# Strassen-Winograd weight products: product order, output placement, a DMA-side weight sum, and full-depth use in the output and FFN projections

A Trainium2 kernel in Tile, reviewed for correctness before it was run.

## The reference

~~~python
import math
import jax, jax.numpy as jnp
from jax import lax
import numpy as np
D_MODEL = 2048
BATCH = 1
SEQ = 256
DEPTH = 1
N_MEM = 256
MIX_W = D_MODEL // 2
GLA_HEADS = 4
GLA_DV = MIX_W // GLA_HEADS
GLA_DK = GLA_DV // 2
GLA_RANK = 16
GLA_TAU = 16.0
GLA_CHUNK = 64
SB_HEADS = 8
SB_DH = MIX_W // SB_HEADS
SB_BLOCK = 128
MEM_HEADS = 4
MEM_DH = MIX_W // MEM_HEADS
N_BRANCH = 3
D_FF = int(math.ceil(8 * D_MODEL / 3 / 256) * 256)
EPS = 1e-6
SPLIT_SIZES = [
    GLA_HEADS * GLA_DK,
    GLA_HEADS * GLA_DK,
    GLA_HEADS * GLA_DV,
    GLA_HEADS * GLA_DV,
    GLA_RANK,
    SB_HEADS * SB_DH,
    SB_HEADS * SB_DH,
    SB_HEADS * SB_DH,
    MEM_HEADS * MEM_DH,
    N_BRANCH * D_MODEL,
]
IN_W = int(sum(SPLIT_SIZES))
SPLIT_POINTS = [int(p) for p in np.cumsum(SPLIT_SIZES)[:-1]]
kernel_name = "hybrid_gla_stickbreaking_memxattn_gated"
def rmsnorm(x, g):
    xf = x.astype(jnp.float32)
    y = xf * lax.rsqrt(jnp.mean(xf * xf, axis=-1, keepdims=True) + EPS)
    return (y * g.astype(jnp.float32)).astype(x.dtype)
def gla_mixer(q, k, v, log_a):
    B, T, H, dk = q.shape
    dv = v.shape[-1]
    N = T // GLA_CHUNK
    def chunk(a):
        return a.astype(jnp.float32).reshape(B, N, GLA_CHUNK, H, a.shape[-1]).transpose(0, 3, 1, 2, 4)
    qc = chunk(q) * (dk ** -0.5)
    kc, vc, gc = chunk(k), chunk(v), chunk(log_a)
    b = jnp.cumsum(gc, axis=3)
    b_last = b[:, :, :, -1:, :]
    q_e = qc * jnp.exp(b)
    k_e = kc * jnp.exp(-b)
    k_d = kc * jnp.exp(b_last - b)
    decay = jnp.exp(b_last[:, :, :, 0, :])
    causal = jnp.tril(jnp.ones((GLA_CHUNK, GLA_CHUNK), dtype=bool))
    s = jnp.where(causal, jnp.einsum('bhncd,bhnsd->bhncs', q_e, k_e), 0.0)
    o_intra = jnp.einsum('bhncs,bhnsv->bhncv', s, vc)
    def step(S, inp):
        qe, kd, vv, dec = inp
        o = jnp.einsum('bhcd,bhdv->bhcv', qe, S)
        S = S * dec[..., :, None] + jnp.einsum('bhcd,bhcv->bhdv', kd, vv)
        return S, o
    xs = (jnp.moveaxis(q_e, 2, 0), jnp.moveaxis(k_d, 2, 0), jnp.moveaxis(vc, 2, 0), jnp.moveaxis(decay, 2, 0))
    S0 = jnp.zeros((B, H, dk, dv), jnp.float32)
    _, o_inter = lax.scan(step, S0, xs)
    o = o_intra + jnp.moveaxis(o_inter, 0, 2)
    return o.transpose(0, 2, 3, 1, 4).reshape(B, T, H, dv)
def stick_breaking_mixer(q, k, v):
    B, T, H, d = q.shape
    NB = T // SB_BLOCK
    scale = d ** -0.5
    qt = q.transpose(0, 2, 1, 3)
    kt = k.transpose(0, 2, 1, 3)
    vt = v.transpose(0, 2, 1, 3)
    idx = jnp.arange(SB_BLOCK)
    later = (idx[:, None] > idx[None, :]).astype(jnp.float32)
    outs = []
    for i in range(NB):
        L = (i + 1) * SB_BLOCK
        qi = qt[:, :, i * SB_BLOCK:L]
        kb = kt[:, :, :L]
        vb = vt[:, :, :L]
        z = jnp.einsum('bhqd,bhkd->bhqk', qi, kb).astype(jnp.float32) * scale
        mask = jnp.arange(L)[None, :] < (i * SB_BLOCK + idx)[:, None]
        l = jnp.where(mask, jax.nn.log_sigmoid(-z), 0.0).reshape(B, H, SB_BLOCK, i + 1, SB_BLOCK)
        within = jnp.einsum('bhqnj,js->bhqns', l, later)
        tot = jnp.sum(l, axis=-1)
        after = lax.cumsum(tot, axis=3, reverse=True) - tot
        rest = (within + after[..., None]).reshape(B, H, SB_BLOCK, L)
        A = jnp.where(mask, jnp.exp(jax.nn.log_sigmoid(z) + rest), 0.0)
        outs.append(jnp.einsum('bhqk,bhkd->bhqd', A.astype(vb.dtype), vb))
    out = jnp.concatenate(outs, axis=2)
    return out.transpose(0, 2, 1, 3).reshape(B, T, H * d)
def memory_mixer(q, mem_k, mem_v):
    B, T, H, d = q.shape
    s = jnp.einsum('bthd,bmhd->bhtm', q, mem_k).astype(jnp.float32) * (d ** -0.5)
    p = jax.nn.softmax(s, axis=-1)
    o = jnp.einsum('bhtm,bmhd->bthd', p.astype(mem_v.dtype), mem_v)
    return o.reshape(B, T, H * d)
def setup_inputs(seed: int = 0) -> dict:
    key = jax.random.key(seed)
    ks = jax.random.split(key, 24)
    L, D = DEPTH, D_MODEL
    def w(k, shape, fan_in):
        return jax.random.normal(k, shape, jnp.float32) * (fan_in ** -0.5)
    def gain(k, shape):
        return 1.0 + 0.02 * jax.random.normal(k, shape, jnp.float32)
    return {
        "x": jax.random.normal(ks[0], (BATCH, SEQ, D), jnp.float32),
        "mem": jax.random.normal(ks[1], (BATCH, N_MEM, D), jnp.float32),
        "attn_norm": gain(ks[2], (L, D)),
        "w_in": w(ks[3], (L, D, IN_W), D),
        "gla_w_a2": w(ks[4], (L, GLA_RANK, GLA_HEADS * GLA_DK), GLA_RANK),
        "gla_b_a": 0.1 * jax.random.normal(ks[5], (L, GLA_HEADS * GLA_DK), jnp.float32),
        "gla_out_norm": gain(ks[6], (L, GLA_DV)),
        "w_br_gla": w(ks[7], (L, GLA_HEADS * GLA_DV, D), GLA_HEADS * GLA_DV),
        "sb_q_norm": gain(ks[8], (L, SB_DH)),
        "sb_k_norm": gain(ks[9], (L, SB_DH)),
        "w_br_sb": w(ks[10], (L, SB_HEADS * SB_DH, D), SB_HEADS * SB_DH),
        "mem_norm": gain(ks[11], (L, D)),
        "w_mem_kv": w(ks[12], (L, D, 2 * MEM_HEADS * MEM_DH), D),
        "mem_q_norm": gain(ks[13], (L, MEM_DH)),
        "mem_k_norm": gain(ks[14], (L, MEM_DH)),
        "w_br_mem": w(ks[15], (L, MEM_HEADS * MEM_DH, D), MEM_HEADS * MEM_DH),
        "w_o": w(ks[16], (L, D, D), D),
        "ffn_norm": gain(ks[17], (L, D)),
        "w_gate_up": w(ks[18], (L, D, 2 * D_FF), D),
        "w_down": w(ks[19], (L, D_FF, D), D_FF),
    }
def reference(x, mem, attn_norm, w_in, gla_w_a2, gla_b_a, gla_out_norm, w_br_gla,
              sb_q_norm, sb_k_norm, w_br_sb, mem_norm, w_mem_kv, mem_q_norm, mem_k_norm,
              w_br_mem, w_o, ffn_norm, w_gate_up, w_down):
    B, T, D = x.shape
    M = mem.shape[1]
    for l in range(DEPTH):
        h = rmsnorm(x, attn_norm[l])
        proj = h @ w_in[l]
        (gq, gk, gv, gr, ga1, sq, sk, sv, mq, gates) = jnp.split(proj, SPLIT_POINTS, axis=-1)
        log_a = jax.nn.log_sigmoid((ga1 @ gla_w_a2[l] + gla_b_a[l]).astype(jnp.float32)) / GLA_TAU
        o_gla = gla_mixer(gq.reshape(B, T, GLA_HEADS, GLA_DK), gk.reshape(B, T, GLA_HEADS, GLA_DK),
                          gv.reshape(B, T, GLA_HEADS, GLA_DV), log_a.reshape(B, T, GLA_HEADS, GLA_DK))
        o_gla = rmsnorm(o_gla, gla_out_norm[l]).reshape(B, T, GLA_HEADS * GLA_DV).astype(x.dtype)
        y_gla = (o_gla * jax.nn.silu(gr)) @ w_br_gla[l]
        q_sb = rmsnorm(sq.reshape(B, T, SB_HEADS, SB_DH), sb_q_norm[l])
        k_sb = rmsnorm(sk.reshape(B, T, SB_HEADS, SB_DH), sb_k_norm[l])
        y_sb = stick_breaking_mixer(q_sb, k_sb, sv.reshape(B, T, SB_HEADS, SB_DH)) @ w_br_sb[l]
        mem_kv = rmsnorm(mem, mem_norm[l]) @ w_mem_kv[l]
        m_k, m_v = jnp.split(mem_kv, 2, axis=-1)
        m_k = rmsnorm(m_k.reshape(B, M, MEM_HEADS, MEM_DH), mem_k_norm[l])
        m_v = m_v.reshape(B, M, MEM_HEADS, MEM_DH)
        q_m = rmsnorm(mq.reshape(B, T, MEM_HEADS, MEM_DH), mem_q_norm[l])
        y_mem = memory_mixer(q_m, m_k, m_v) @ w_br_mem[l]
        g = jax.nn.sigmoid(gates.reshape(B, T, N_BRANCH, D))
        merged = g[:, :, 0] * y_gla + g[:, :, 1] * y_sb + g[:, :, 2] * y_mem
        x = x + merged @ w_o[l]
        h2 = rmsnorm(x, ffn_norm[l])
        gate, up = jnp.split(h2 @ w_gate_up[l], 2, axis=-1)
        x = x + (jax.nn.silu(gate) * up) @ w_down[l]
    return x
_drawn_inputs = setup_inputs
def setup_inputs(seed=0):
    import zlib
    import numpy as np
    out = dict(_drawn_inputs(seed))
    spreads = {}
    factors = {'attn_norm': 3.408,
     'gla_b_a': 4.056,
     'gla_out_norm': 8.0,
     'sb_q_norm': 29.378,
     'sb_k_norm': 25.3,
     'mem_norm': 8.0,
     'mem_q_norm': 8.0,
     'mem_k_norm': 8.0,
     'ffn_norm': 12.112}
    for name, (base, spread) in spreads.items():
        noise = np.random.default_rng([zlib.crc32(name.encode()), seed]).standard_normal(out[name].shape)
        drawn = base * np.exp(spread * noise) if base else spread * noise
        out[name] = __import__('jax').numpy.asarray(drawn.astype(out[name].dtype))
    for name, factor in factors.items():
        out[name] = (out[name] * factor).astype(out[name].dtype)
    return out
~~~

## The kernel before

This version passed the check below.

~~~python
from contextlib import ExitStack
import numpy as np
import concourse.bass as bass
import concourse.tile as tile
from concourse import mybir
from concourse._compat import with_exitstack
F32 = mybir.dt.float32
F32R = mybir.dt.float32r
I32 = mybir.dt.int32
AF = mybir.ActivationFunctionType
ALU = mybir.AluOpType
AX = mybir.AxisListType
P = 128
T = 256
D = 2048
KD = D // P
NB = 512
KG = 4
MIX = 1024
GH, GDK, GDV, GR, GC = 4, 128, 256, 16, 64
SH, SD = 8, 128
MH, MD = 4, 256
FF = 5632
EPS = 1e-6
TAU = 16.0
SP = KG
PAD = 96
A_GA = 3072
O_GQ, O_GK, O_GV, O_GR, O_SQ = 0, 512, 1024, 2048, 3072
O_SK, O_SV, O_MQ, O_G = O_SQ + MIX, O_SQ + 2 * MIX, O_SQ + 3 * MIX, O_SQ + 4 * MIX
VECS = {
    "mem_norm": 16,
    "attn_norm": 16,
    "ffn_norm": 16,
    "mem_k_norm": 2,
    "mem_q_norm": 2,
    "gla_out_norm": 2,
    "sb_q_norm": 1,
    "sb_k_norm": 1,
}
C_ID, C_STRICT, C_CAUSAL = 0, P, 2 * P
C_R = 3 * P
R_LATER, R_ONES, R_TRI, R_REST, R_IND = (P * i for i in range(5))
R_W = R_IND + 2
C_W = C_R + R_W
def constants():
    i, j = np.arange(P)[:, None], np.arange(P)[None, :]
    same = (i // GC) == (j // GC)
    blocks = [
        i == j,
        i < j,
        (i <= j) & same,
        i > j,
        np.ones((P, P), bool),
        (i <= j) & same,
        (i > j) & same,
        (i // GC) == np.arange(P // GC)[None, :],
    ]
    scale = [1, 1, 1, 1, 1, 1 / TAU, 1 / TAU, 1 / TAU]
    return np.concatenate([b.astype(np.float32) * np.float32(s) for b, s in zip(blocks, scale)], 1)
@with_exitstack
def trunk(ctx: ExitStack, tc: tile.TileContext, a, out):
    nc = tc.nc
    PS = bass.MemoryType.PSUM
    dve, act, pe = nc.vector, nc.scalar, nc.tensor
    const = ctx.enter_context(tc.tile_pool(name="const", bufs=1))
    IT = 2 * NB
    dram = ctx.enter_context(tc.tile_pool(name="dram", bufs=1, space=bass.MemoryType.DRAM))
    free_raw, splits, turn = [], [], [0]
    def widen(name, raw, w):
        pool = ctx.enter_context(tc.tile_pool(name=name, bufs=1, side="right", reuse_waits="tile"))
        free_raw.extend([(pool, raw)] * raw)
        splits.extend([(pool, w)] * w)
    pad = ctx.enter_context(tc.tile_pool(name="pad", bufs=1, side="right"))
    pad.tile([P, PAD], F32, name="pad")
    widen("ring1", 3, 4)
    small = ctx.enter_context(tc.tile_pool(name="small", bufs=2))
    main = ctx.enter_context(tc.tile_pool(name="main", bufs=1))
    xpool = ctx.enter_context(tc.tile_pool(name="xpool", bufs=1))
    ps = ctx.enter_context(tc.tile_pool(name="ps", bufs=4, space=PS))
    def acc():
        return ps.tile([P, NB], F32, tag="acc", name="acc", bufs=4)
    def tmp():
        return ps.tile([P, NB], F32, tag="tmp", name="tmp", bufs=4)
    background = []
    def step():
        while background:
            try:
                return next(background[0])
            except StopIteration:
                background.pop(0)
    def flush():
        while background:
            step()
    def pipelined(stages, n, gap):
        for r in range(n + gap * (len(stages) - 1)):
            for i in reversed(range(len(stages))):
                j = r - gap * i
                if 0 <= j < n:
                    stages[i](j)
                    yield
    def split(hi, lo, src, scale=None):
        if scale is None:
            act.copy(hi, src)
            dve.tensor_tensor(lo, src, hi.bitcast(F32), op=ALU.subtract)
        else:
            act.activation(hi, src, AF.Copy, scale=scale)
            dve.scalar_tensor_tensor(lo, src, scale, hi.bitcast(F32), op0=ALU.mult, op1=ALU.subtract)
    def rsqrt_mean(ss, n, width):
        m = small.tile([P, width], F32, name="rs_m", bufs=4)
        dve.tensor_scalar(m[:], ss, 1.0 / n, EPS, op0=ALU.mult, op1=ALU.add)
        h = small.tile([P, width], I32, name="rs_h", bufs=4)
        dve.tensor_scalar(h[:], m[:].bitcast(I32), 1, None, op0=ALU.logical_shift_right)
        yi = small.tile([P, width], I32, name="rs_i", bufs=4)
        dve.tensor_scalar(yi[:], h[:], float(0x5F3759DF), -1.0, op0=ALU.subtract, op1=ALU.mult)
        y = yi[:].bitcast(F32)
        for k in range(4):
            t = small.tile([P, width], F32, name="rs_t", bufs=4)
            dve.scalar_tensor_tensor(t[:], y, -0.5, y, op0=ALU.mult, op1=ALU.mult)
            dve.tensor_tensor(t[:], t[:], m[:], op=ALU.mult)
            yn = small.tile([P, width], F32, name=f"rs_y{k}", bufs=4)
            dve.scalar_tensor_tensor(yn[:], t[:], 1.5, y, op0=ALU.add, op1=ALU.mult)
            y = yn[:]
        return y
    def loads():
        slot = free_raw.pop(0)
        buf = slot[0].tile([P, KG, NB], F32, tag="raw", name="raw", bufs=slot[1])
        return buf, lambda: free_raw.append(slot)
    def parts():
        turn[0] += 1
        pool, n = splits[turn[0] % len(splits)]
        return [pool.tile([P, IT], F32R, tag=f"w{x}", name=f"w{x}", bufs=n) for x in "hl"]
    def piece():
        return kit.tile([P, NB], F32, tag="cv", name="cv", bufs=8)
    def gemm(xs, w, c0, row0=0, first=(), load=nc.sync.dma_start):
        o = [acc() for _ in range(2)]
        nk = len(xs)
        sizes = list(first)
        sizes += [min(KG, nk - k) for k in range(sum(sizes), nk, KG)]
        k0 = 0
        for n in sizes:
            xp = [x() if callable(x) else x for x in xs[k0 : k0 + n]]
            raw, done = loads()
            r0 = row0 + k0
            load(raw[:, :n], w[c0 // NB, :, r0 : r0 + n])
            for g in range(0, n, 2):
                m = min(2, n - g)
                wh, wl = (x[:].rearrange("p (k n) -> p k n", k=2) for x in parts())
                split(wh[:, :m], wl[:, :m], raw[:, g : g + m])
                if g + m == n:
                    done()
                for t in range(2):
                    s = slice(t * P, (t + 1) * P)
                    for j in range(m):
                        xh, xl = xp[g + j]
                        k = k0 + g + j
                        pe.matmul(o[t][:], xh[:, s], wh[:, j], start=k == 0, stop=False)
                        pe.matmul(o[t][:], xh[:, s], wl[:, j], start=False, stop=False)
                        pe.matmul(o[t][:], xl[:, s], wh[:, j], start=False, stop=k == nk - 1)
                step()
            k0 += n
        return o
    def sgemm(xs, forms, w, blks, p, row0=0, late=False):
        nk = len(xs)
        o = {(t, j): acc() for t in range(2) for j in range(2)}
        x0, x1 = tmp(), tmp()
        c, q, loaded, begun = {}, {}, {}, set()
        def load(j, k):
            raw, done = loads()
            n = min(KG, nk - k)
            nc.sync.dma_start(raw[:, :n], w[blks[j], :, row0 + k : row0 + k + n])
            return raw, done
        def mm(dst, xp, wh, wl, last):
            xh, xl = xp
            pe.matmul(dst[:], xh, wh, start=id(dst) not in begun, stop=False, skip_group_check=True)
            begun.add(id(dst))
            pe.matmul(dst[:], xh, wl, start=False, stop=False, skip_group_check=True)
            pe.matmul(dst[:], xl, wh, start=False, stop=last, skip_group_check=True)
        def half(raw, g):
            wh, wl = (x[:].rearrange("p (k n) -> p k n", k=2) for x in parts())
            split(wh, wl, raw[:, g : g + 2])
            return wh, wl
        def prod(dst, left, b, last, *sums):
            for g in range(0, p, 2):
                for to, of in sums:
                    x, y = (q[i][0][:, g : g + 2] for i in (to, of))
                    dve.tensor_tensor(x, x, y, op=ALU.add)
                wh, wl = half(q[b][0], g)
                for i in range(2):
                    mm(dst, left[g + i], wh[:, i], wl[:, i], last and g + i == p - 1)
                step()
        def single(h, t):
            return [[x[:, t * P : (t + 1) * P] for x in xs[h * SP + i]] for i in range(SP)]
        def formed(f):
            return [[x[:, f, i] for x in forms] for i in range(SP)]
        def put(at, *src):
            if late:
                c[at] = piece()
                dst = c[at][:]
            else:
                dst = o[at][:]
                begun.add(id(o[at]))
            if len(src) == 1:
                act.copy(dst, src[0][:])
            else:
                dve.tensor_tensor(dst, src[0][:], src[1][:], op=ALU.subtract)
        def fetch(i, j, k):
            q[i] = load(j, k)
            loaded.update({(j, k + g): (q[i][0], g, None) for g in range(p, SP, 2)})
        def p1():
            fetch(21, 0, SP)
            prod(x0, single(1, 0), 21, False)
            put((0, 0), x0)
        def p2(last):
            fetch(11, 0, 0)
            prod(o[0, 0], single(0, 0), 11, last)
        def p3(last):
            if 12 not in q:
                fetch(12, 1, 0)
            prod(o[0, 1], formed(0), 12, last)
        def q4(last):
            prod(o[1, 0], single(0, 1), 11, last, (11, 21))
        def p5():
            fetch(22, 1, SP)
            prod(x1, formed(1), 21, True, (21, 22))
            c["p5"] = piece()
            act.copy(c["p5"][:], x1[:])
        def p6():
            if 12 not in q:
                fetch(12, 1, 0)
            prod(x0, formed(2), 21, False, (22, 12), (21, 12))
            put((0, 1), c["p5"], x0)
        def p7():
            prod(x0, formed(3), 22, True)
            put((1, 0), x0)
            put((1, 1), c["p5"], x0)
        def rest(j, k, last):
            if (j, k) not in loaded:
                raw, done = load(j, k)
                loaded.update({(j, k + g): (raw, g, done if g or k + 2 == nk else None) for g in (0, 2)})
            raw, g, done = loaded[j, k]
            wh, wl = half(raw, g)
            if done:
                done()
            for t in range(2):
                for i in range(2):
                    xp = [x[:, t * P : (t + 1) * P] for x in xs[k + i]]
                    mm(o[t, j], xp, wh[:, i], wl[:, i], (t, j) in last and i == 1)
            step()
        r0, r1 = ([(rest, j, k) for k in range(2 * SP, nk, 2)] for j in range(2))
        l21, l22, l11, l12 = (
            [(rest, j, k + g) for g in range(p, SP, 2)] for j, k in ((0, SP), (1, SP), (0, 0), (1, 0))
        )
        a, b, e, f, g, h, i = ((x,) for x in (p1, p2, p3, q4, p5, p6, p7))
        if late:
            seq = [a, *l21, b, *l11, *r0[:2], *r1[:2], g, *l22, e, *l12, *r0[2:3], h, *r0[3:], i, f, *r1[2:]]
        else:
            seq = [a, g, h, b, i, e, *l22, *l12, f, *l21, *l11, *r0, *r1]
        uses = {21: [a, g, h, f, *l21], 22: [g, h, i, *l22], 11: [b, f, *l11], 12: [h, e, *l12]}
        into = {p2: [(0, 0)], p3: [(0, 1)], q4: [(1, 0)]}
        todo = [into.get(x[0], [(t, x[1]) for t in range(2)] if len(x) > 1 else []) for x in seq]
        gone = []
        for n, (what, *args) in enumerate(seq):
            left = {at for later in todo[n + 1 :] for at in later}
            last = [at for at in todo[n] if at not in left]
            what(*args, *([last] if args else [bool(last)] if what in into else []))
            for x, by in uses.items():
                if (what, *args) in by and not any(y in by for y in seq[n + 1 :]):
                    q[x][1]()
            for j in range(2):
                if j not in gone and (p7,) not in seq[n + 1 :] and not {(0, j), (1, j)} & left:
                    gone.append(j)
                    def result(t, j=j):
                        if late:
                            dve.tensor_tensor(c[t, j][:], o[t, j][:], c[t, j][:], op=ALU.add)
                            return c[t, j][:]
                        return o[t, j][:]
                    yield j, result
    def make_forms(parts, place):
        def add(dst, a, b, op=ALU.add):
            dve.tensor_tensor(dst, a, b, op=op)
        def make():
            a = {}
            for k in range(2):
                for i in range(2):
                    at = piece()
                    a[i, k] = at[:].rearrange("p (k t) -> p k t", k=SP)
                    n = 0
                    for h, l in parts:
                        m = h.shape[1]
                        lo, hi = max(k * SP, n), min((k + 1) * SP, n + m)
                        if lo < hi:
                            add(
                                a[i, k][:, lo - k * SP : hi - k * SP],
                                *(x[:, lo - n : hi - n, i * P : (i + 1) * P].bitcast(F32) for x in (h, l)),
                            )
                        n += m
                yield
            a11, a12, a21, a22 = a[0, 0], a[0, 1], a[1, 0], a[1, 1]
            add(a21, a22, a21, ALU.subtract)
            add(a22, a12, a22, ALU.subtract)
            add(a12, a21, a12, ALU.subtract)
            add(a11, a11, a12)
            yield
            for f, s in enumerate((a11, a21, a12, a22)):
                split(place[0][:, f], place[1][:, f], s)
                if f % 2:
                    yield
        background.append(make())
        return place
    def transpose(dst, src):
        pe.transpose(dst, src, ident)
    def load_T(tiles, src, gain, stage):
        have, at = set(), []
        for h, l in tiles:
            at += [(h[:, k], l[:, k]) for k in range(h.shape[1])]
        def chunk(k):
            if k not in have:
                g, G = (k, 1) if k < 2 else (k // 2 * 2, 2)
                have.update(range(g, g + G))
                r = stage.tile([P, 2, T], F32, name="xraw", tag="xraw", bufs=6)
                (nc.scalar if g == 0 and src is a["memT"] else nc.sync).dma_start(
                    r[:, :G], src[g * P : (g + G) * P, :].rearrange("(g p) t -> p g t", p=P)
                )
                if g == 0 and src is a["memT"]:
                    first()
                for j in range(G):
                    split(*at[g + j], r[:, j], gain[:, g + j : g + j + 1])
            return at[k]
        return [lambda k=k: chunk(k) for k in range(KD)]
    def token_rstd(name, src, r, n):
        ss = const.tile([P, 2], F32, name=f"{name}_ss")
        for t in range(2):
            raw, done = loads()
            x = raw[:].rearrange("p g n -> p (g n)")
            nc.sync.dma_start(x, src[t * P : (t + 1) * P, :])
            act.activation(x, x, AF.Square, accum_out=ss[:, t : t + 1])
            done()
            yield
        y = rsqrt_mean(ss[:], D, 2)
        dve.tensor_copy(r[:], y)
        dve.tensor_scalar(n[:], y, -1.0, None, op0=ALU.mult)
    def evac(dst, o, rstd):
        for t in range(2):
            act.activation(dst[:, t], o[t][:], AF.Copy, scale=rstd[:, t : t + 1])
    def project(dst, xs, w, c0, rstd):
        for n in range(0, MIX, NB):
            evac(dst[:, :, n : n + NB], gemm(xs, w, c0 + n), rstd)
    def normed_T(dst, src, heads, dim, gain, scratch):
        ss = small.tile([P, 2, heads], F32, name="hn_ss")
        for t in range(2):
            for n in range(0, MIX, NB):
                sq = scratch()
                act.activation(sq[:], src[:, t, n : n + NB], AF.Square)
                dve.tensor_reduce(
                    ss[:, t, n // dim : (n + NB) // dim],
                    sq[:].rearrange("p (h d) -> p h d", d=dim),
                    axis=AX.X,
                    op=ALU.add,
                )
            yield
        y = rsqrt_mean(ss[:].rearrange("p t h -> p (t h)"), dim, 2 * heads)
        for t in range(2):
            v = src[:, t].rearrange("p (h d) -> p h d", h=heads)
            dve.tensor_tensor(
                v, v, y[:, t * heads : (t + 1) * heads].unsqueeze(2).to_broadcast([P, heads, dim]), op=ALU.mult
            )
            yield
        yield
        e = dim // P
        for c in range(0, 8, 2 * e):
            for q in range(e):
                p = tmp()
                for i in range(2):
                    ch = c + q + i * e
                    for t in range(2):
                        transpose(p[:, i * T + t * P : i * T + (t + 1) * P], src[:, t, ch * P : (ch + 1) * P])
                d = dst[:, c + q : c + q + e + 1 : e, :]
                dve.tensor_scalar(
                    d, p[:].rearrange("p (c t) -> p c t", c=2), gain[:, q : q + 1], None, op0=ALU.mult
                )
                yield
    w_in, w_kv = a["w_in"], a["w_mem_kv"]
    vecs = const.tile([P, sum(VECS.values())], F32, name="vecs")
    def first():
        nc.scalar.dma_start(vecs[:], a["vecs"])
        act.preload_act_table_set("natural_log_exp_and_others")
    gain, i = {}, 0
    for n, cols in VECS.items():
        gain[n] = vecs[:, i : i + cols]
        i += cols
    g_mem, g_attn, g_ffn = gain["mem_norm"], gain["attn_norm"], gain["ffn_norm"]
    g_mk, g_mq, g_sk = gain["mem_k_norm"], gain["mem_q_norm"], gain["sb_k_norm"]
    g_gla = gain["gla_out_norm"]
    opool = tc.alloc_tile_pool(name="opool", bufs=2)
    sec = tc.alloc_tile_pool(name="sec", bufs=1)
    def section(name, tag):
        return sec.tile([P, 2, MIX], F32, tag=tag, name=name)
    def pair(name):
        t = main.tile([P, 2, 2, MIX], F32, tag="resid", name=name)
        return t[:, 0], t[:, 1]
    def chunks(t):
        return t.rearrange("p a b -> p (a b)").rearrange("p (c t) -> p c t", c=8)
    mk, mkT = section("mk", "a"), chunks(section("mkT", "b")[:])
    mv, mqT = pair("mv_mqT")
    mqT = chunks(mqT)
    mempool = tc.alloc_tile_pool(name="mempool", bufs=2)
    zeros = mempool.tile([P, NB], mybir.dt.bfloat16, name="zeros", bufs=1)
    dve.memset(zeros[:], 0.0)
    idle = tmp()
    for _ in range(8):
        pe.matmul(idle[:], zeros[:, :P], zeros[:], start=True, stop=True)
    def outT():
        return [opool.tile([P, 8, T], F32R, tag=f"o{x}", name=f"o{x}") for x in "hl"]
    mems = load_T([outT(), outT()], a["memT"], g_mem, mempool)
    cst = const.tile([P, C_R], F32, name="cst")
    cr = const.tile([P, R_W], F32R, name="cr")
    r_mem, nr_mem, r_x, nr_x = (const.tile([P, 2], F32, name=n) for n in ("r_mem", "nr_mem", "r_x", "nr_x"))
    def load_consts():
        raw, done = loads()
        r = raw[:].rearrange("p g n -> p (g n)")
        nc.sync.dma_start(r[:, :C_W], a["consts"])
        act.copy(cst[:], r[:, :C_R])
        act.copy(cr[:], r[:, C_R:C_W])
        done()
        yield
    o = gemm(mems, w_kv, 0, first=(1, 1, 2))
    ident = cst[:, C_ID : C_ID + P]
    strict = cst[:, C_STRICT : C_STRICT + P]
    causal = cst[:, C_CAUSAL : C_CAUSAL + P]
    xtiles = [xpool.tile([P, KD, T], F32R, name=f"xT{x}", tag=f"xT{x}") for x in "hl"]
    xs = load_T([xtiles], a["xT"], g_attn, mempool)
    ind = cr[:, R_IND : R_IND + 2]
    later, ones, tri, rest = (cr[:, i : i + P] for i in (R_LATER, R_ONES, R_TRI, R_REST))
    g_sqs = const.tile([P, 1], F32, name="g_sqs")
    dve.tensor_scalar(g_sqs[:], gain["sb_q_norm"], SD**-0.5, None, op0=ALU.mult)
    background += [token_rstd("mem", a["mem"], r_mem, nr_mem), load_consts()]
    o1 = gemm(mems, w_kv, NB)
    flush()
    evac(mk[:, :, :NB], o, r_mem)
    evac(mk[:, :, NB:], o1, r_mem)
    def load_x():
        for k in range(0, KD, 2):
            xs[k]()
            yield
    background.append(normed_T(mkT, mk, MH, MD, g_mk, lambda: mempool.tile([P, NB], F32, name="hn_sq", tag="hn")))
    background.append(load_x())
    background.append(token_rstd("x", a["x"], r_x, nr_x))
    project(mv, mems, w_kv, MIX, r_mem)
    flush()
    xs = [x() for x in xs]
    mempool.release()
    att = tc.alloc_tile_pool(name="att", bufs=2)
    def ring(tag, bufs, dtype=F32):
        return att.tile([P, NB], dtype, tag=tag, name=tag, bufs=bufs)
    def ra():
        return ring("ra", 4)
    def rb():
        return ring("rb", 2)
    def rc():
        return ring("rc", 2, F32R)
    def rd():
        return ring("rd", 2, F32R)
    o_mem = outT()
    m_pr, m_prT = {}, {}
    def m_scores(h):
        s = tmp()
        sv = s[:].rearrange("p (t m) -> p t m", t=2)
        for t in range(2):
            for e in range(2):
                c = 2 * h + e
                pe.matmul(sv[:, t], mqT[:, c, t * P : (t + 1) * P], mkT[:, c, :], start=e == 0, stop=e == 1)
        mx = small.tile([P, 2], F32, name="mx")
        dve.tensor_reduce(mx[:], sv, axis=AX.X, op=ALU.max)
        dve.tensor_scalar(mx[:], mx[:], -(MD**-0.5), None, op0=ALU.mult)
        m_pr[h] = pr = ra()[:].rearrange("p (a b) -> p a b", a=2)
        sm = small.tile([P, 2], F32, name="sm")
        for t in range(2):
            act.activation(
                pr[:, t], sv[:, t], AF.Exp, bias=mx[:, t : t + 1], scale=MD**-0.5, accum_out=sm[:, t : t + 1]
            )
        dve.reciprocal(sm[:], sm[:])
        for t in range(2):
            dve.tensor_scalar(pr[:, t], pr[:, t], sm[:, t : t + 1], None, op0=ALU.mult)
    def m_turn(h):
        pr = m_pr.pop(h)
        pt = tmp()
        for m in range(2):
            for t in range(2):
                transpose(pt[:, m * T + t * P : m * T + (t + 1) * P], pr[:, t, m * P : (m + 1) * P])
        m_prT[h] = prT = rb()[:].rearrange("p (a b) -> p a b", a=2)
        act.copy(prT.rearrange("p m t -> p (m t)"), pt[:])
    def m_out(h):
        prT = m_prT.pop(h)
        o = tmp()
        for e in range(2):
            for m in range(2):
                pe.matmul(
                    o[:, e * T : (e + 1) * T],
                    mv[:, m, h * MD + e * P : h * MD + (e + 1) * P],
                    prT[:, m],
                    start=m == 0,
                    stop=m == 1,
                )
        split(*(x[:, 2 * h : 2 * h + 2].rearrange("p c t -> p (c t)") for x in o_mem), o[:])
    mq = section("mq", "d")
    project(mq, xs, w_in, O_MQ, r_x)
    background.append(normed_T(mqT, mq, MH, MD, g_mq, ra))
    background.append(pipelined((m_scores, m_turn, m_out), MH, 1))
    sq = section("sq", "a")
    project(sq, xs, w_in, O_SQ, r_x)
    sk = section("sk", "d")
    sqT = None
    evac(sk[:, :, :NB], gemm(xs, w_in, O_SK), r_x)
    flush()
    skT, sv_ = pair("skT_sv")
    skT = chunks(skT)
    sqT = chunks(section("sqT", "b")[:])
    background.append(normed_T(sqT, sq, SH, SD, g_sqs, ra))
    evac(sk[:, :, NB:], gemm(xs, w_in, O_SK + NB), r_x)
    background.append(normed_T(skT, sk, SH, SD, g_sk, ra))
    project(sv_, xs, w_in, O_SV, r_x)
    o_sb = outT()
    W = 3 * P
    def diagonal(x):
        return x[:, :W].rearrange("p (b q) -> p b q", b=3)[:, 0:3:2, :]
    strict2 = strict.unsqueeze(1).to_broadcast([P, 2, P])
    s_l, s_n = {}, {}
    def s_scores(h):
        z = tmp()
        pe.matmul(z[:, 0:T], skT[:, h, 0:P], sqT[:, h, :], start=True, stop=True)
        pe.matmul(z[:, T:W], skT[:, h, P:T], sqT[:, h, P:T], start=True, stop=True)
        s_l[h] = ls = ra()
        act.activation(ls[:, :W], z[:, :W], AF.Abs)
        act.activation(ls[:, :W], ls[:, :W], AF.Exp, scale=-1.0)
        act.activation(ls[:, :W], ls[:, :W], AF.Ln, bias=1.0)
        nl = rb()
        dve.scalar_tensor_tensor(nl[:, :W], z[:, :W], 0.0, ls[:, :W], op0=ALU.max, op1=ALU.add)
        dve.scalar_tensor_tensor(ls[:, :W], z[:, :W], 0.0, ls[:, :W], op0=ALU.min, op1=ALU.subtract)
        dve.tensor_tensor(diagonal(nl), diagonal(nl), strict2, op=ALU.mult)
        s_n[h] = nh, nlo = rc(), rd()
        split(nh[:, :W], nlo[:, :W], nl[:, :W])
    def s_rest(h):
        ls = s_l[h]
        r = tmp()
        for i, n in enumerate(s_n.pop(h)):
            pe.matmul(r[:, :W], later, n[:, :W], start=i == 0, stop=False)
            pe.matmul(r[:, P:T], ones, n[:, T:W], start=False, stop=i == 1)
        dve.tensor_tensor(ls[:, :W], ls[:, :W], r[:, :W], op=ALU.subtract)
        act.activation(ls[:, :W], ls[:, :W], AF.Exp)
        dve.tensor_tensor(diagonal(ls), diagonal(ls), strict2, op=ALU.mult)
    def s_out(h):
        ls = s_l.pop(h)
        o = tmp()
        pe.matmul(o[:, 0:T], sv_[:, 0, h * SD : (h + 1) * SD], ls[:, 0:T], start=True, stop=False)
        pe.matmul(o[:, P:T], sv_[:, 1, h * SD : (h + 1) * SD], ls[:, T:W], start=False, stop=True)
        split(o_sb[0][:, h], o_sb[1][:, h], o[:, :T])
    flush()
    background.append(pipelined((s_scores, s_rest, s_out), SH, 1))
    gqk, gv = section("gqk", "a"), section("gv", "d")
    project(gqk, xs, w_in, O_GQ, r_x)
    project(gv, xs, w_in, O_GV, r_x)
    a2 = att.tile([GR, 512], F32, name="a2", bufs=1)
    nc.scalar.dma_start(a2[:], a["gla_w_a2"])
    ba = att.tile([P, 512], F32, name="ba", bufs=1)
    nc.scalar.dma_start(ba[:], a["gla_b_a"])
    raw, done = loads()
    raw = raw[:].rearrange("p g n -> p (g n)").rearrange("p (k n) -> p k n", k=KD)
    nc.sync.dma_start(raw, a["w_ga"])
    p = tmp()
    for k0 in range(0, KD, 8):
        hi, lo = (x[:].rearrange("p (k n) -> p k n", k=8) for x in parts())
        split(hi, lo, raw[:, k0 : k0 + 8])
        if k0 == 8:
            done()
        for j in range(8):
            xh, xl = xs[k0 + j]
            pe.matmul(p[:, :T], hi[:, j], xh, start=k0 + j == 0, stop=False)
            pe.matmul(p[:, :T], hi[:, j], xl, start=False, stop=False)
            pe.matmul(p[:, :T], lo[:, j], xh, start=False, stop=k0 + j == KD - 1)
    gaT = att.tile([GR, T], F32, name="gaT", bufs=1)
    dve.tensor_copy(gaT[:], p[:GR, :T])
    flush()
    def sigmoid(dst, o, t, table):
        if table:
            act.activation(dst, o, AF.Sigmoid, scale=r_x[:, t : t + 1])
        else:
            act.activation(dst, o, AF.Exp, scale=nr_x[:, t : t + 1])
            dve.tensor_scalar(dst, dst, 3e38, None, op0=ALU.min)
            act.activation(dst, dst, AF.Ln, bias=1.0)
            act.activation(dst, dst, AF.Exp, scale=-1.0)
    def gate():
        return att.tile([P, NB], F32, tag="sg", name="sg", bufs=2)[:]
    S = [att.tile([P, GDV], F32, name=f"S{h}", bufs=1) for h in range(GH)]
    o_gla, g_og = [], []
    causal4 = causal.bitcast(I32).unsqueeze(1).to_broadcast([P, GH, P])
    gr = section("gr", "b")
    def gla():
        for t in range(2):
            u = tmp()
            pe.matmul(u[:], gaT[:, t * P : (t + 1) * P], a2[:], start=True, stop=True)
            ls = ra()
            dve.scalar_tensor_tensor(ls[:], u[:], r_x[:, t : t + 1], ba[:], op0=ALU.mult, op1=ALU.add)
            e = rb()
            act.activation(e[:], ls[:], AF.Abs)
            act.activation(e[:], e[:], AF.Exp, scale=-1.0)
            act.activation(e[:], e[:], AF.Ln, bias=1.0)
            dve.scalar_tensor_tensor(ls[:], ls[:], 0.0, e[:], op0=ALU.min, op1=ALU.subtract)
            lh, ll = rc(), rd()
            split(lh[:], ll[:], ls[:])
            yield
            yield
            yield
            b, bl, dc = tmp(), tmp(), tmp()
            for dst, w in ((b, tri), (bl, rest)):
                pe.matmul(dst[:], w, lh[:], start=True, stop=False)
                pe.matmul(dst[:], w, ll[:], start=False, stop=True)
            for h in range(GH):
                for i, l in enumerate((lh, ll)):
                    pe.matmul(
                        dc[:, 2 * h : 2 * h + 2], l[:, h * GDK : (h + 1) * GDK], ind, start=i == 0, stop=i == 1
                    )
            qe, ke, kd = ra(), ra(), ra()
            act.activation(qe[:], b[:], AF.Exp)
            act.activation(ke[:], b[:], AF.Exp, scale=-1.0)
            act.activation(kd[:], bl[:], AF.Exp)
            dec = small.tile([P, 2 * GH], F32, name="g_dec")
            act.activation(dec[:], dc[:, : 2 * GH], AF.Exp)
            dve.scalar_tensor_tensor(qe[:], gqk[:, t, :512], GDK**-0.5, qe[:], op0=ALU.mult, op1=ALU.mult)
            dve.tensor_tensor(ke[:], gqk[:, t, 512:], ke[:], op=ALU.mult)
            dve.tensor_tensor(kd[:], gqk[:, t, 512:], kd[:], op=ALU.mult)
            yield
            yield
            turned = []
            for src in (qe, ke):
                p = tmp()
                for h in range(GH):
                    transpose(p[:, h * P : (h + 1) * P], src[:, h * GDK : (h + 1) * GDK])
                turned.append(rb()[:].rearrange("p (h t) -> p h t", h=GH))
                dve.tensor_copy(turned[-1].rearrange("p h t -> p (h t)"), p[:])
                yield
            qeT, keT = turned
            yield
            p = tmp()
            for h in range(GH):
                pe.matmul(p[:, h * P : (h + 1) * P], keT[:, h], qeT[:, h], start=True, stop=True)
            sT = ra()[:].rearrange("p (h t) -> p h t", h=GH)
            nc.gpsimd.memset(sT, 0.0)
            dve.copy_predicated(sT, causal4, p[:].rearrange("p (h t) -> p h t", h=GH))
            yield
            yield
            og = opool.tile([P, GH, GDV], F32, name="g_og", tag="g_og")
            ss = small.tile([P, GH], F32, name="g_ss")
            o = [tmp(), tmp()]
            ov = [o[h // 2][:, h % 2 * GDV : (h % 2 + 1) * GDV] for h in range(GH)]
            vh = [gv[:, t, h * GDV : (h + 1) * GDV] for h in range(GH)]
            for c in range(2):
                s = slice(c * GC, (c + 1) * GC)
                for h in range(GH):
                    if c == 0:
                        pe.matmul(ov[h], sT[:, h], vh[h], start=h % 2 == 0, stop=False, skip_group_check=True)
                    if (t, c) != (0, 0):
                        pe.matmul(ov[h][s], qeT[:, h, s], S[h][:], start=False, stop=c == 1, skip_group_check=True)
                if (t, c) != (1, 1):
                    d = [tmp(), tmp()]
                    for h in range(GH):
                        dh = d[h // 2][:, h % 2 * GDV : (h % 2 + 1) * GDV]
                        pe.matmul(dh, kd[s, h * GDK : (h + 1) * GDK], vh[h][s], start=True, stop=True)
                        if (t, c) == (0, 0):
                            dve.tensor_copy(S[h][:], dh)
                        else:
                            f = dec[:, 2 * h + c : 2 * h + c + 1]
                            dve.scalar_tensor_tensor(S[h][:], S[h][:], f, dh, op0=ALU.mult, op1=ALU.add)
                    yield
                    yield
            for h in range(GH):
                act.activation(og[:, h], ov[h], AF.Square, accum_out=ss[:, h : h + 1])
                dve.tensor_copy(og[:, h], ov[h])
            y = rsqrt_mean(ss[:], GDV, GH)
            yield
            dve.tensor_tensor(og[:], og[:], y.unsqueeze(2).to_broadcast([P, GH, GDV]), op=ALU.mult)
            yield
            ogf = og[:].rearrange("p h d -> p (h d)")
            dve.tensor_tensor(ogf, ogf, gr[:, t], op=ALU.mult)
            yield
            g_og.append(ogf)
    def gla_T():
        o_gla.extend(outT())
        for t, ogf in enumerate(g_og):
            for c in range(0, 8, 4):
                for e_ in range(2):
                    p = tmp()
                    for q in range(2):
                        ch = c + e_ + 2 * q
                        transpose(p[:, q * P : (q + 1) * P], ogf[:, ch * P : (ch + 1) * P])
                    split(
                        *(x[:, c + e_ : c + e_ + 3 : 2, t * P : (t + 1) * P] for x in o_gla),
                        p[:, :T].rearrange("p (c t) -> p c t", c=2),
                        g_gla[:, e_ : e_ + 1],
                    )
                    yield
    for n in range(0, MIX, NB):
        o = gemm(xs, w_in, O_GR + n)
        if n == 0:
            background.append(gla())
        for t in range(2):
            sg = gate()
            sigmoid(sg, o[t][:], t, False)
            v = gr[:, t, n : n + NB]
            act.activation(v, o[t][:], AF.Copy, scale=r_x[:, t : t + 1])
            dve.tensor_tensor(v, v, sg, op=ALU.mult)
    def to_chunks(src, n, hi, lo, gain):
        yield
        for c in range(0, 4, 2):
            p = tmp()
            for q in range(2):
                for t in range(2):
                    i = n + (c + q) * P
                    transpose(p[:, q * T + t * P : q * T + (t + 1) * P], src[t][:, i : i + P])
            if gain is None:
                split(*(x[:, c : c + 2].rearrange("p c t -> p (c t)") for x in (hi, lo)), p[:])
            else:
                for q in range(2):
                    i = n // P + c + q
                    split(hi[:, c + q], lo[:, c + q], p[:, q * T : (q + 1) * T], gain[:, i : i + 1])
            yield
    merged = main.tile([P, 2, D], F32, name="merged", tag="resid")
    def merge(g, y, n, first):
        for t in range(2):
            m = merged[:, t, n : n + NB]
            if first:
                dve.tensor_tensor(m, y[t][:], g[t], op=ALU.mult)
            else:
                dve.tensor_tensor(g[t], y[t][:], g[t], op=ALU.mult)
                dve.tensor_tensor(m, m, g[t], op=ALU.add)
    def pairs(t):
        return [(t[0][:, k], t[1][:, k]) for k in range(8)]
    xo = pairs(o_mem)
    for n in range(0, D, NB):
        g = gemm(xs, w_in, O_G + n)
        sg = [gate() for _ in range(2)]
        for t in range(2):
            sigmoid(sg[t], g[t][:], t, False)
        merge(sg, gemm(xo, a["w_br_mem"], n), n, True)
    flush()
    att.release()
    sec.release()
    widen("ring2", 2, 1)
    kit = mrg = tc.alloc_tile_pool(name="mrg", bufs=1, reuse_waits="tile")
    def form_tiles(name):
        return [kit.tile([P, 4, SP, P], F32R, name=f"{name}{x}", bufs=1) for x in "hl"]
    sx = make_forms([xtiles], form_tiles("sx"))
    background.append(gla_T())
    tm, later_on = [], []
    for b, w_br in ((1, "w_br_sb"), (0, "w_br_gla")):
        if b == 0:
            flush()
        xo = pairs((o_gla, o_sb)[b])
        for n0 in range(0, D, 2 * NB):
            gs = []
            k = (b * D + n0) // NB
            for _, result in sgemm(xs, sx, a["w_gate"], (k, k + 1), 4, late=b == 1 and n0 == 0):
                gs.append([piece()[:] for t in range(2)])
                for t in range(2):
                    act.activation(gs[-1][t], result(t), AF.Sigmoid, scale=r_x[:, t : t + 1])
            if b == 0 and n0 > 0:
                sm_ = make_forms(tm[:1], form_tiles("sx"))
            for n, g in zip((n0, n0 + NB), gs):
                merge(g, gemm(xo, a[w_br], n), n, False)
                if b == 0:
                    if n == n0:
                        tm.append(outT())
                    part = [x[:, n // NB % 2 * 4 : n // NB % 2 * 4 + 4] for x in tm[-1]]
                    (background if len(tm) == 1 else later_on).append(
                        to_chunks([merged[:, t] for t in range(2)], n, *part, None)
                    )
    background += later_on
    ms = pairs(tm[0]) + pairs(tm[1])
    hh = xpool.tile([P, KD, T], F32R, name="hh", tag="xTh")
    hl = xpool.tile([P, KD, T], F32R, name="hl", tag="xTl")
    x2 = None
    x2d = dram.tile([P, 2, D], F32, name="x2d")
    ss = small.tile([P, 2, 4], F32, name="x2_ss", bufs=1)
    for n0 in range(0, D, 2 * NB):
        xr = []
        for n in (n0, n0 + NB):
            xr.append(opool.tile([P, 2, NB], F32, name="xr", tag="g_og"))
            nc.sync.dma_start(xr[-1][:], a["x"][:, n : n + NB].rearrange("(t p) n -> p t n", p=P))
        for j, result in sgemm(ms, sm_, a["w_o"], (n0 // NB, n0 // NB + 1), 2, late=n0 == 0):
            if x2 is None:
                x2 = main.tile([P, 2, D], F32, name="x2", tag="resid")
            n = n0 + j * NB
            for t in range(2):
                v = x2[:, t, n : n + NB]
                dve.tensor_tensor(v, result(t), xr[j][:, t], op=ALU.add)
                act.activation(xr[j][:, t], v, AF.Square, accum_out=ss[:, t, n // NB : n // NB + 1])
                nc.gpsimd.dma_start(x2d[:, t, n : n + NB], v)
            k = n // P
            background.append(
                to_chunks([x2[:, t] for t in range(2)], n, hh[:, k : k + 4], hl[:, k : k + 4], g_ffn)
            )
    hs = [(hh[:, k], hl[:, k]) for k in range(KD)]
    s2 = small.tile([P, 2], F32, name="s2")
    dve.tensor_reduce(s2[:], ss[:], axis=AX.X, op=ALU.add)
    r2 = const.tile([P, 2], F32, name="r2")
    dve.tensor_copy(r2[:], rsqrt_mean(s2[:], D, 2))
    mrg.release()
    opool.release()
    kit = ctx.enter_context(tc.tile_pool(name="ffn", bufs=1, reuse_waits="tile"))
    widen("ring3", 0, 1)
    sf = make_forms([(hh, hl)], form_tiles("sf"))
    NF = FF // NB
    for part in (range(0, 4), range(4, 8), range(8, NF)):
        fs, tiles = [], []
        for i in part:
            for j, result in sgemm(hs, sf, a["w_gate_up"], (i, NF + i), 2 if i % 4 == 2 or i == 0 else 4, late=i == 0):
                if j == 0:
                    g = [piece()[:] for t in range(2)]
                    for t in range(2):
                        act.activation(g[t], result(t), AF.Silu, scale=r2[:, t : t + 1])
                    continue
                u = [piece()[:] for t in range(2)]
                for t in range(2):
                    dve.scalar_tensor_tensor(u[t], result(t), r2[:, t : t + 1], g[t], op0=ALU.mult, op1=ALU.mult)
            f = [kit.tile([P, 4, T], F32R, name=f"f{x}", bufs=4) for x in "hl"]
            background.append(to_chunks(u, 0, *f, None))
            tiles.append(f)
            fs += [(f[0][:, k], f[1][:, k]) for k in range(4)]
            if len(tiles) == 2:
                sd = main.tile([P, 2, 4, SP, P], F32R, name="sd", tag="resid")
                sd = make_forms(tiles, [sd[:, 0], sd[:, 1]])
        final = part[-1] == NF - 1
        if final:
            x2s = [kit.tile([P, D], F32, tag=f"sf{x}", name="x2s", bufs=1) for x in "hl"]
            for t in range(2):
                nc.gpsimd.dma_start(x2s[t][:], x2d[:, t])
        def stored(n, result, width=NB):
            for t in range(2):
                for c in range(0, NB, width):
                    v = x2s[t][:, n + c : n + c + width]
                    dve.tensor_tensor(v, v, result(t)[:, c : c + width], op=ALU.add)
                    nc.sync.dma_start(out[t * P : (t + 1) * P, n + c : n + c + width], v)
        for n0 in range(0, D, 2 * NB):
            if final and n0 > 0:
                for n in (n0, n0 + NB):
                    o = gemm(fs, a["w_down"], n, row0=4 * part[0])
                    stored(n, lambda t: o[t], NB // 2 if n + NB == D else NB)
                continue
            blks = (n0 // NB, n0 // NB + 1)
            for j, result in sgemm(fs, sd, a["w_down"], blks, 2 if final else 4, row0=4 * part[0]):
                n = n0 + j * NB
                if final:
                    stored(n, result)
                    continue
                for t in range(2):
                    v = piece()
                    act.copy(v[:], result(t))
                    nc.gpsimd.dma_start(x2d[:, t, n : n + NB], v[:], accum_op=ALU.add)
def kernel(**inputs):
    import concourse.bacc as bacc
    from concourse.bass_utils import run_bass_kernel_spmd
    def cols(v):
        return np.ascontiguousarray(v.reshape(-1, P).T)
    v = {k: np.asarray(x)[0] for k, x in inputs.items()}
    arrays = {
        "x": v["x"],
        "xT": np.ascontiguousarray(v["x"].T),
        "mem": v["mem"],
        "memT": np.ascontiguousarray(v["mem"].T),
        "gla_b_a": np.ascontiguousarray(np.broadcast_to(v["gla_b_a"], (P, v["gla_b_a"].size))),
        "consts": constants(),
    }
    def tiled(w):
        k, n = w.shape
        return np.ascontiguousarray(w.reshape(k // P, P, n // NB, NB).transpose(2, 1, 0, 3))
    w = v["w_in"]
    arrays["w_ga"] = np.ascontiguousarray(w[:, A_GA : A_GA + P].reshape(KD, P, P).transpose(1, 0, 2))
    w = np.concatenate([w[:, :A_GA], w[:, A_GA + GR :]], 1)
    arrays["w_in"] = tiled(np.concatenate([w[:, :O_G], w[:, O_G + 2 * D :]], 1))
    arrays["w_gate"] = tiled(w[:, O_G : O_G + 2 * D])
    arrays["gla_w_a2"] = v["gla_w_a2"]
    arrays["vecs"] = np.concatenate([cols(v[n]) for n in VECS], 1)
    for n in ("w_mem_kv", "w_br_gla", "w_br_sb", "w_br_mem"):
        arrays[n] = tiled(v[n])
    arrays["w_o"] = tiled(v["w_o"])
    arrays["w_gate_up"] = tiled(v["w_gate_up"])
    arrays["w_down"] = tiled(v["w_down"])
    nc = bacc.Bacc("TRN2", target_bir_lowering=False, num_devices=1)
    a = {
        n: nc.dram_tensor(f"in_{n}", x.shape, mybir.dt.from_np(x.dtype), kind="ExternalInput").ap()
        for n, x in arrays.items()
    }
    out = nc.dram_tensor("out", (T, D), F32, kind="ExternalOutput").ap()
    with tile.TileContext(nc) as tc:
        trunk(tc, a, out)
    r = run_bass_kernel_spmd(nc, [{f"in_{n}": x for n, x in arrays.items()}], core_ids=[0])
    return r.results[0]["out"][None]
~~~

## The change

The change runs the Strassen-Winograd product over all four K chunks per half in every `sgemm` call, where `w_o` and parts of the FFN used two. The sum B22 += B12 moves from VectorE to an accumulating DMA on the GpSimd queue. In the ordinary variant the second-row corrections go to SBUF pieces instead of being seeded into PSUM. The plain K chunks are interleaved between the Strassen products, so that TensorE has work while the weight sums are made.

~~~diff
--- before.py
+++ after.py
@@ -193,9 +193,9 @@
             return [[x[:, t * P : (t + 1) * P] for x in xs[h * SP + i]] for i in range(SP)]
         def formed(f):
             return [[x[:, f, i] for x in forms] for i in range(SP)]
         def put(at, *src):
-            if late:
+            if late or at[0]:
                 c[at] = piece()
                 dst = c[at][:]
             else:
                 dst = o[at][:]
@@ -227,9 +227,10 @@
             act.copy(c["p5"][:], x1[:])
         def p6():
             if 12 not in q:
                 fetch(12, 1, 0)
-            prod(x0, formed(2), 21, False, (22, 12), (21, 12))
+            nc.gpsimd.dma_start(q[22][0][:, :p], q[12][0][:, :p], accum_op=ALU.add)
+            prod(x0, formed(2), 21, False, (21, 12))
             put((0, 1), c["p5"], x0)
         def p7():
             prod(x0, formed(3), 22, True)
             put((1, 0), x0)
@@ -253,10 +254,12 @@
         )
         a, b, e, f, g, h, i = ((x,) for x in (p1, p2, p3, q4, p5, p6, p7))
         if late:
             seq = [a, *l21, b, *l11, *r0[:2], *r1[:2], g, *l22, e, *l12, *r0[2:3], h, *r0[3:], i, f, *r1[2:]]
+        elif p == SP:
+            seq = [a, g, *r0[:2], h, *r0[2:], e, *r1[:2], i, b, *r1[2:3], f, *r1[3:]]
         else:
-            seq = [a, g, h, b, i, e, *l22, *l12, f, *l21, *l11, *r0, *r1]
+            seq = [a, *l21, g, *r0[:2], h, *r0[2:], e, *l12, *r1[:1], i, *l22, b, *l11, *r1[1:3], f, *r1[3:]]
         uses = {21: [a, g, h, f, *l21], 22: [g, h, i, *l22], 11: [b, f, *l11], 12: [h, e, *l12]}
         into = {p2: [(0, 0)], p3: [(0, 1)], q4: [(1, 0)]}
         todo = [into.get(x[0], [(t, x[1]) for t in range(2)] if len(x) > 1 else []) for x in seq]
         gone = []
@@ -270,9 +273,9 @@
             for j in range(2):
                 if j not in gone and (p7,) not in seq[n + 1 :] and not {(0, j), (1, j)} & left:
                     gone.append(j)
                     def result(t, j=j):
-                        if late:
+                        if (t, j) in c:
                             dve.tensor_tensor(c[t, j][:], o[t, j][:], c[t, j][:], op=ALU.add)
                             return c[t, j][:]
                         return o[t, j][:]
                     yield j, result
@@ -785,9 +788,9 @@
         xr = []
         for n in (n0, n0 + NB):
             xr.append(opool.tile([P, 2, NB], F32, name="xr", tag="g_og"))
             nc.sync.dma_start(xr[-1][:], a["x"][:, n : n + NB].rearrange("(t p) n -> p t n", p=P))
-        for j, result in sgemm(ms, sm_, a["w_o"], (n0 // NB, n0 // NB + 1), 2, late=n0 == 0):
+        for j, result in sgemm(ms, sm_, a["w_o"], (n0 // NB, n0 // NB + 1), 4, late=n0 == 0):
             if x2 is None:
                 x2 = main.tile([P, 2, D], F32, name="x2", tag="resid")
             n = n0 + j * NB
             for t in range(2):
@@ -812,9 +815,9 @@
     NF = FF // NB
     for part in (range(0, 4), range(4, 8), range(8, NF)):
         fs, tiles = [], []
         for i in part:
-            for j, result in sgemm(hs, sf, a["w_gate_up"], (i, NF + i), 2 if i % 4 == 2 or i == 0 else 4, late=i == 0):
+            for j, result in sgemm(hs, sf, a["w_gate_up"], (i, NF + i), 4, late=i == 0):
                 if j == 0:
                     g = [piece()[:] for t in range(2)]
                     for t in range(2):
                         act.activation(g[t], result(t), AF.Silu, scale=r2[:, t : t + 1])
@@ -846,9 +849,9 @@
                     o = gemm(fs, a["w_down"], n, row0=4 * part[0])
                     stored(n, lambda t: o[t], NB // 2 if n + NB == D else NB)
                 continue
             blks = (n0 // NB, n0 // NB + 1)
-            for j, result in sgemm(fs, sd, a["w_down"], blks, 2 if final else 4, row0=4 * part[0]):
+            for j, result in sgemm(fs, sd, a["w_down"], blks, 4, row0=4 * part[0]):
                 n = n0 + j * NB
                 if final:
                     stored(n, result)
                     continue
~~~

## The check

The check is the build for the chip, then a run in the instruction-level simulator with its race detector on. The run must end, and the outputs must be finite and agree with the reference within bounds. The ways it can end:

A. it passes
B. a data race: two accesses to the same memory (SBUF, PSUM or DRAM) that nothing orders, a PSUM bank conflict among them
C. a semaphore race: a wait that different increments can meet, or an increment or clear that is not ordered with a wait and can change what the wait sees
D. deadlock or hang: instructions wait on each other for ever, whether the build finds the cycle, the simulator stops, or the run times out
E. NaN or inf turns up in an output or on the way
F. wrong values: finite, but they differ from the reference by more than the check allows
G. a read of memory that was never written or still holds another tile's data, or an access out of bounds
H. the build refuses the kernel: no space, an operand or instruction that the hardware rules do not allow, or a check of the builder such as low-precision accumulation
I. the chip stops the program with an error

## The review, before the run

**Algebra.** With forms f0 = A11−A12−A21+A22, f1 = A22−A21, f2 = A22−A21−A12 and f3 = A12−A22, all four outputs still expand to the right blocks. Dropping `(22, 12)` from p6's sums is sound. p6 multiplies only B21, p5 has already read the old B22, and p7 is the only later reader of B22.

**Accumulating DMA.** It writes `q[22][0][:, :p]` and reads `q[12][0][:, :p]`, fp32 on both sides, from GpSimd as the Trainium skill's "DMA: Bandwidth & Descriptors" page requires. All accesses are to tracked tiles, so p5's reads, the DMA and p7's split are ordered. The slot of 12 is returned only after p6 and p3. Safe.

**Raw slots.** There are five after `widen("ring2", 2, 1)`. The new order holds at most four. The late order holds 21, 11, 22, 12 and one `rest` buffer, five in all. `free_raw.pop(0)` never meets an empty list.

**PSUM.** o[0,0] and o[0,1] are seeded by `put`, in banks whose bits earlier full-width matmuls set. o[1,0] and o[1,1] are not in `begun`, so their first matmul has start=True. `result` adds `c[t, j]` once per call, and each consumer calls it once per t. Safe.

**Yield order.** With nk=16, j=0 comes at q4 and j=1 after `r1[3:]`, as the gate/up consumer needs. With nk=12, j=1 comes first, but `stored` uses j.

**Pieces.** By program order, live `cv` tiles stay within eight.

**Forms and background steps.** `make_forms` only queues a generator, and nothing forces it to finish before `formed(f)` is read. Only the number of `step()` calls does so. The tightest case is `sf`, queued after `w_o` and used by the late `sgemm` of gate/up block 0.

- In the second `w_o` call (n0=1024) the tail is now `*r1[2:3], f, *r1[3:]`. Block j=0 is yielded at q4 and queues `to_chunks` for n=1024. One `rest` follows, so one step, which only reaches that generator's opening `yield`. Before the change, four `rest` calls followed j=0 and finished it.
- Then `to_chunks` for n=1536 and `sf` are queued, with no `flush()`.
- The late order at p=4 is p1 (2 steps), p2 (2), `r0[:2]` (2), `r1[:2]` (2), then p5: eight steps before p5.
- Steps 1 and 2 finish chunks 8–11. Steps 3 to 5 run the n=1536 generator. Steps 6, 7 and 8 are `sf`'s k=0 sums, k=1 sums and the Winograd differences.
- The split that writes forms 0 and 1 is `sf`'s fourth `next`, which is step 9.

p5 issues `prod(x1, formed(1), 21, True, (21, 22))`. Its first half runs matmuls on `left[0]` and `left[1]`, that is `sfh[:, 1, 0]` and `sfh[:, 1, 1]` with their low parts. `step()` is called only after those matmuls, so they precede the first write of the `sf` tiles in program order. No dependency can repair this: the tracker sees a read with no writer and then a later write.

The tiles belong to the new `ffn` pool, opened after `mrg` and `opool` are released. The bytes are unwritten for this tile or still another tile's.

In the old version, `to_chunks` for n=1536 took steps 1–3 and `sf` took steps 4–8, so form 1 was written at step 7, before p5. The new order is one step short.

**Other form users.** `sx` finishes within five of eight steps. `sm_` finishes inside the eight steps of the two preceding `gemm` calls. `sd` has a whole `sgemm` to finish. Chunks `hs[8..11]` are written at steps 1 and 2, before `r0[0]`. For nk=12, chunks 8–11 are written by step 3 of the four before `r0[0]`.

**Numerics.** p=4 was already used for the gates and most of gate/up. The added rounding is small.

**Least trusted place.** p5 of gate/up block 0, reading `sf`. The remaining doubt is how the tools report it: as an unwritten read, as a build refusal, or as a slot that is never granted.

A 4%, B 2%, C 1%, D 7%, E 6%, F 3%, G 66%, H 10%, I 1%

Forecast: G

## The result

The version read memory that it had not written, or went out of bounds.

~~~text
RuntimeError: Attempt to read data for sbuf tensor sfh_7402 (id: 1221) accessed memory that's potentially conflicting with
  - oh_6565 (line 417, id: 1076)
~~~

## The repair

A later version passed the same check. Against the failing version:

~~~diff
--- before.py
+++ after.py
@@ -254,7 +254,7 @@
         )
         a, b, e, f, g, h, i = ((x,) for x in (p1, p2, p3, q4, p5, p6, p7))
         if late:
-            seq = [a, *l21, b, *l11, *r0[:2], *r1[:2], g, *l22, e, *l12, *r0[2:3], h, *r0[3:], i, f, *r1[2:]]
+            seq = [a, *l21, b, *l11, *r0, *r1[:1], (flush,), g, *l22, *r1[1:2], h, e, *l12, *r1[2:3], i, f, *r1[3:]]
         elif p == SP:
             seq = [a, g, *r0[:2], h, *r0[2:], e, *r1[:2], i, b, *r1[2:3], f, *r1[3:]]
         else:
~~~

## Why

The fault is an order fault in the code that emits instructions. `make_forms` returns the `sf` tiles at once but only queues the generator that fills them. Each `step()` call advances that queue by one `yield`. Nothing in `formed(f)` checks that the generator has run far enough.

**Work queued ahead of form 1.** The changed ordinary orders end in `f, *r1[3:]`. In the second `w_o` call (n0=1024), block j=0 becomes complete at `f` (q4), because its other products are already done. Its `to_chunks` is queued there, and only one `rest` follows, so it gets one step and stops at its opening `yield`. Two yields are left. The `to_chunks` for n=1536 adds three. The split that writes forms 0 and 1 lies in `sf`'s fourth `next`. Form 1 therefore needs 2 + 3 + 4 = 9 steps.

**Steps available.** The failing late order at p=4 gives p1 two steps, p2 two, `r0[:2]` two and `r1[:2]` two, which is eight. `l21` and `l11` are empty. Then p5 runs `prod(x1, formed(1), 21, True, (21, 22))`, whose first half emits matmuls on `left[0]` and `left[1]` before its own `step()`. That `step()` would have been the ninth.

**The message.** `mm` reads `xh` first, which here is a slice of `sfh`. The tile had no earlier write, so its bytes still counted as an older tile's. The `ffn` pool opens after `opool.release()`, and `oh` is the name that `outT` gives an `opool` tile. Hence `sfh_7402` "potentially conflicting with" `oh_6565`.

**Why the earlier version passed.** Its order ended `*r0, *r1`, so four rests followed j=0 and finished that `to_chunks`. Form 1 needed 3 + 4 = 7 steps, and the late order at p=2 also gave eight before p5. The `w_o` change from 2 to 4 is not needed for the fault: by the same count, the new `else` order also leaves one rest after `f` (not run).

**The repair.** It changes only the late order, and does two things.

- `(flush,)` before `g` drains the whole background queue, so the `sf` forms are written before p5 whatever the backlog. The loop accepts it: `into.get` gives it an empty list, and `flush` is called without arguments.
- `*r0, *r1[:1]` before p5 raises the count to 2 + 2 + 4 + 1 = 9. By that count form 1 would be written just in time even without the flush.

Both put the write before the read, so this is a cure and does not merely silence the check. Neither was run alone. The flush is the part that does not depend on a count. The later moves (`*r1[1:2]` after `g`, `e` after `h`, `*r1[2:3]` before `i`) have nothing to do with the fault: they come after the flush.

The accumulating DMA, the `put` change, `(t, j) in c`, the p=4 arguments and the new ordinary orders stay in the version that passed, so none of them fails this check once the late order is repaired.

**Not settled.** The message names no instruction, so that the reader is p5's first matmul follows from the count alone. It does not say which `outT()` call made `oh_6565`. The flush stands in late calls only; the `w_down` calls, which read `sd`, still rely on step counts.

## On a chip

Yes, by the code: the matmuls of p5's first half stand before the first write of `sfh`, so no wait on that write could protect them, and they would take whatever older bytes lie there as the stationary operand, giving wrong products with nothing shown that would raise an error. The Trainium skill's "Trainium Architecture — The Big Picture" says that engines are ordered only by semaphores, so the chip would not supply the missing order. Not run on a chip.

## The review in hindsight

The review was right, in cause and in letter. The deciding step was to treat `make_forms` as a queued generator and count `step()` calls against yields: two yields left for n=1024, three for n=1536, form 1 in the fourth `next` of `sf`, eight steps before p5. It also saw that p5's own `step()` comes after its first matmuls, and it compared the old order, where form 1 was written at step 7. The tool then named the tile the review had named.

One real weakness: "By program order, live `cv` tiles stay within eight" is stated without a count, in a review that counts elsewhere. No harm showed: the repaired version, whose late order differs, keeps the eight slots and passes.

## What to carry to other kernels

Where a kernel fills tiles from generators advanced by a step call, reordering the work can change how many steps come before a consumer. For each consumer, count the yields still queued, those of earlier generators included, against the steps that run before its first read. A dependency tracker that goes by the order of emission orders a read after a write only if the write was emitted first. Emptying the queue before the first consumer takes the place of the count for the generators queued by then.
